# A change to a kernel

A Trainium2 kernel in Tile. Each change is traced through the code before it is run; then its result is given, and at the end why.

## The inputs

From the reference program:

~~~python
D_MODEL = 1024
BATCH = 1
SEQ = 1024
DEPTH = 1
ATT_HEADS = 8
ATT_KV_HEADS = 2
ATT_HEAD_DIM = 64
ATT_GROUP = ATT_HEADS // ATT_KV_HEADS
WINDOW = 128
ATT_BLOCK = 128
RET_HEADS = 4
RET_KEY_DIM = 128
RET_VAL_DIM = 256
RET_CHUNK = 128
D_FF = -(-8 * D_MODEL // (3 * 256)) * 256
EPS = 1e-6
ATT_Q_W = ATT_HEADS * ATT_HEAD_DIM
ATT_KV_W = ATT_KV_HEADS * ATT_HEAD_DIM
RET_QK_W = RET_HEADS * RET_KEY_DIM
RET_V_W = RET_HEADS * RET_VAL_DIM
IN_WIDTHS = (ATT_Q_W, ATT_KV_W, ATT_KV_W, RET_QK_W, RET_QK_W, RET_V_W, RET_V_W, D_MODEL, D_MODEL)
D_IN = sum(IN_WIDTHS)
kernel_name = "hybrid_swa_sink_alibi_retention_gated_swiglu"
_drawn_inputs = setup_inputs
def setup_inputs(seed: int = 0) -> dict:
    key = jax.random.key(seed)
    ks = jax.random.split(key, 16)
    f32 = jnp.float32
    def w(k, shape, fan_in):
        return jax.random.normal(k, shape, f32) * (fan_in ** -0.5)
    return {
        "x": jax.random.normal(ks[0], (BATCH, SEQ, D_MODEL), f32),
        "norm_mix": 1.0 + 0.02 * jax.random.normal(ks[1], (DEPTH, D_MODEL), f32),
        "w_in": w(ks[2], (DEPTH, D_MODEL, D_IN), D_MODEL),
        "att_sinks": 0.5 * jax.random.normal(ks[3], (DEPTH, ATT_HEADS), f32),
        "ret_gn_gain": 1.0 + 0.02 * jax.random.normal(ks[4], (DEPTH, RET_V_W), f32),
        "w_att_o": w(ks[5], (DEPTH, ATT_Q_W, D_MODEL), ATT_Q_W),
        "w_ret_o": w(ks[6], (DEPTH, RET_V_W, D_MODEL), RET_V_W),
        "w_out": w(ks[7], (DEPTH, D_MODEL, D_MODEL), D_MODEL),
        "norm_ffn": 1.0 + 0.02 * jax.random.normal(ks[8], (DEPTH, D_MODEL), f32),
        "w_gate": w(ks[9], (DEPTH, D_MODEL, D_FF), D_MODEL),
        "w_up": w(ks[10], (DEPTH, D_MODEL, D_FF), D_MODEL),
        "w_down": w(ks[11], (DEPTH, D_FF, D_MODEL), D_FF),
        "final_norm": 1.0 + 0.02 * jax.random.normal(ks[12], (D_MODEL,), f32),
    }
def setup_inputs(seed=0):
    import zlib
    import numpy as np
    out = dict(_drawn_inputs(seed))
    spreads = {}
    factors = {'norm_mix': 3.416,
     'att_sinks': 35.392,
     'ret_gn_gain': 8.0,
     'norm_ffn': 12.333,
     'final_norm': 8.352}
    for name, (base, spread) in spreads.items():
        noise = np.random.default_rng([zlib.crc32(name.encode()), seed]).standard_normal(out[name].shape)
        drawn = base * np.exp(spread * noise) if base else spread * noise
        out[name] = __import__('jax').numpy.asarray(drawn.astype(out[name].dtype))
    for name, factor in factors.items():
        out[name] = (out[name] * factor).astype(out[name].dtype)
    return out
~~~

## The kernel

This version passes the check below. Parts that the changes do not touch are left out, as marked.

~~~python
from contextlib import ExitStack
import numpy as np
import concourse.bass as bass
import concourse.tile as tile
from concourse import mybir
from concourse.masks import make_identity
from concourse._compat import with_exitstack
F32 = mybir.dt.float32
F32R = mybir.dt.float32r
AF = mybir.ActivationFunctionType
ALU = mybir.AluOpType
P = 128
S = 1024
D = 1024
FF = 2816
KD = D // P
NH = 2
HT = S // NH
NB = S // P
NF = FF // P
EPS = 1e-6
@with_exitstack
def trunk(ctx, tc, xT, gmix, gffn, ggn, gfin, sinks, w_in, w_rv, w_att_o, w_ret_o, w_out,
          w_gate, w_up, w_down, c_bias, c_bias0, c_mask, c_mT, c_dt, c_dq, c_dk, outT):
# ... lines 25 to 27 left out
    const = ctx.enter_context(tc.tile_pool(name="const", bufs=1))
    sm = ctx.enter_context(tc.tile_pool(name="sm", bufs=3))
    up = ctx.enter_context(tc.tile_pool(name="up", bufs=NSLOT))
    wst = ExitStack()
    wp = wst.enter_context(tc.tile_pool(name="wp", bufs=4))
    dr = ctx.enter_context(tc.tile_pool(name="dr", bufs=1, space=bass.MemoryType.DRAM))
    pj = ctx.enter_context(tc.tile_pool(name="pj", bufs=4, space=bass.MemoryType.PSUM))
    pa = ctx.enter_context(tc.tile_pool(name="pa", bufs=4, space=bass.MemoryType.PSUM))
    def ut(name, dt=F32):
        return up.tile([P, HT], dt, tag="u", name=name)
    def bank(name):
        return pj.tile([P, 512], F32, tag="pj", name=name)
    def abank(name):
        return pa.tile([P, 512], F32, tag="pa", name=name)
    def cload(src, name, pool=None, dt=F32):
        t = (pool or const).tile(list(src.shape), dt, name=name)
        nc.gpsimd.dma_start(t, src)
        return t
    gmix_s = const.tile([P, KD], F32, name="gmix_s")
    nc.scalar.dma_start(gmix_s, gmix)
    ident = const.tile([P, P], F32, name="ident")
    make_identity(nc, ident)
    ones = const.tile([P, 1], F32, name="ones")
    nc.gpsimd.memset(ones, 1.0)
    mhalf = const.tile([P, 4], F32, name="mhalf")
    nc.gpsimd.memset(mhalf, -0.5)
    d_m1 = dr.tile([KD, NH, P, HT], F32, name="d_m1")
# ... lines 55 to 61 stand in the diff
        nc.scalar.copy(out=hi, in_=raw)
        low(lo, raw, hi, eng)
    def wpart(w, a, b=1024, eng=None):
        hi, lo, raw, src = w
        c = slice(a, min(b, src.shape[1]))
        nc.sync.dma_start(raw[:, c], src[:, c])
        split(raw[:, c], hi[:, c], lo[:, c], eng)
    def wload(src, name, defer=False):
        if len(src.shape) == 3:
            src = src.rearrange("p k c -> p (k c)")
        n = src.shape[1]
        raw = wp.tile([P, 1024], F32, tag="raw", name=name + "_r", bufs=2)
        hi = wp.tile([P, 1024], F32R, tag="whi", name=name + "_h")
        lo = wp.tile([P, 1024], F32R, tag="wlo", name=name + "_l")
        w = hi, lo, raw, src
        if not defer:
            wpart(w, 0)
        return w
    def mm3(ps, wh, wl, xh, xl, start, stop):
        nc.tensor.matmul(ps, lhsT=wh, rhs=xh, start=start, stop=False)
        nc.tensor.matmul(ps, lhsT=wh, rhs=xl, start=False, stop=False)
        nc.tensor.matmul(ps, lhsT=wl, rhs=xh, start=False, stop=stop)
    def proj_half(w, X, half, nk, name):
        wh, wl = w[:2]
        ps = bank(name)
        for k in range(nk):
            c = slice(k * P, (k + 1) * P)
            xh, xl = X[k][half]
            mm3(ps, wh[:, c], wl[:, c], xh, xl, k == 0, k == nk - 1)
        return ps
    def gained(src, g, name):
        hi = ut(name + "_h", F32R)
        lo = ut(name + "_l", F32R)
        nc.scalar.activation(hi, src, AF.Copy, scale=g)
        nc.vector.scalar_tensor_tensor(out=lo, in0=src, scalar=g, in1=hi.bitcast(F32), op0=ALU.mult, op1=ALU.subtract)
        return hi, lo
    def square_acc(acc, src, first, name):
        if first:
            nc.scalar.activation(acc, src, AF.Square)
        else:
# ... lines 102 to 114 stand in the diff
        nc.gpsimd.tensor_tensor(out=r, in0=r, in1=mhalf[:, :nb], op=ALU.pow)
        return r
    def rstd_bcast(r, n, name, bank=bank):
        nb = n // P
        psb = bank(name + "_b")
        for t in range(nb):
            nc.tensor.matmul(psb[:, t * P:(t + 1) * P], lhsT=r[:, t:t + 1].broadcast_to([P, P]), rhs=ident,
                             start=True, stop=True)
        return psb[:, :n]
    xv = xT.rearrange("(k p) (h c) -> k h p c", p=P, h=NH)
    ov = outT.rearrange("(k p) c -> k p c", p=P)
    wz = const.tile([P, 256], mybir.dt.bfloat16, name="wz")
    nc.vector.memset(wz, 0.0)
    pw = abank("warm")
    for a in range(18):
        nc.tensor.matmul(pw[:, :256], lhsT=wz[:, :P], rhs=wz, start=True, stop=True)
    hT = [[None, None] for _ in range(KD)]
    bc1 = [wp.tile([P, HT], F32, name=f"bc1{a}", bufs=1) for a in range(NH)]
    rn = const.tile([P, NB], F32, name="rn")
    wk = wload(w_in[U_AK], "wak", defer=True)
    wv = wload(w_in[U_AV], "wav", defer=True)
    wpart(wk, 0, 256)
    xs = [[None, None] for _ in range(KD)]
    lastx = [None]
    def xload(k, half):
        t = ut(f"x{k}{half}")
        lastx[0] = nc.sync.dma_start(t, xv[k, half])
        xs[k][half] = t
        hT[k][half] = gained(t, gmix_s[:, k:k + 1], f"z{k}{half}")
    def kv_step(ps, w, k, half):
        c = slice(k * P, (k + 1) * P)
        xh, xl = hT[k][half]
        mm3(ps, w[0][:, c], w[1][:, c], xh, xl, k == 0, k == KD - 1)
    W = {}
    pk_, pv_, accs = [], [], []
    region = ExitStack()
    region.enter_context(tc.manual_schedule(engines={mybir.EngineType.SP}))
    for half in range(NH):
        pk_.append(bank(f"ak_p{half}"))
        pv_.append(abank(f"av_p{half}"))
        for k in range(KD):
# ... lines 156 to 166 left out
            else:
                kv_step(pv_[half], wv, k, half)
                if k == 5:
                    rr = [rstd_sum([accs[0]], HT, "rs10", rn[:, 0:4], abank)]
# ... lines 171 to 173 left out
        if half == 1:
            after = ExitStack()
            after.enter_context(tc.issue_after(getattr(lastx[0], "ins", lastx[0])))
            W["q", 0] = wload(w_in[U_AQ], "waq0")
            region.close()
        acc = ut(f"ssq{half}")
        for k in range(KD):
            square_acc(acc, xs[k][half], k == 0, f"sq{k}{half}")
        accs.append(acc)
    gffn_s = cload(gffn, "gffn_s")
    ggn_s = cload(ggn, "ggn_s")
    gfin_s = cload(gfin, "gfin_s")
    sink_s = cload(sinks, "sink_s")
    dk_s = cload(c_dk, "dk_s")
    def times_rstd(out, ps, half, scale=None):
        if scale is None:
# ... lines 190 to 193 left out
    def store(dst, t):
        nc.scalar.dma_start(dst, t)
# ... lines 196 to 203 left out
    with tc.tile_pool(name="kp", bufs=1) as kp:
# ... lines 205 to 262 left out
        def s1(i, half, n2):
# ... lines 264 to 268 left out
            for m in range(2):
# ... lines 270 to 272 left out
                lo = P if n == 0 else 0
# ... lines 274 to 293 left out
            js = slice(4 * n2, 4 * n2 + 4)
# ... lines 295 to 313 left out
        def s2(i, half, n2):
            pt = abank(f"pt{i}{half}{n2}")
            for c in range(4):
                cs = slice(c * P, (c + 1) * P)
                nc.tensor.transpose(pt[:, cs], U[i, half][2][n2][:, cs], ident)
            pair = []
            for d in range(2):
# ... lines 321 to 324 left out
                hi = ut(f"pmh{i}{half}{n2}{d}", F32R)
                lo = ut(f"pml{i}{half}{n2}{d}", F32R)
# ... lines 327 to 329 left out
        def s3(i, half, n2):
            if n2 == 0:
                att[i][half] = ut(f"ath{i}{half}", F32R), ut(f"atl{i}{half}", F32R)
            ah, al = att[i][half]
            po = abank(f"po{i}{half}{n2}")
            for m in range(2):
# ... lines 336 to 338 left out
                for d in ds_:
                    b = n - d
                    bs = slice((b % 4) * P, (b % 4 + 1) * P)
# ... lines 342 to 345 left out
            cs = slice(n2 * 256, (n2 + 1) * 256)
# ... lines 347 to 396 left out
        for half in range(NH):
# ... lines 398 to 405 left out
    RT = {}
# ... lines 407 to 411 left out
        ps = proj_half(W["r" + which, h], hT, half, KD, f"r{which}_p{h}{half}")
# ... lines 413 to 415 left out
    def rv_chunk(h, c2):
        if c2 == 0:
            W["rv", h] = [wload(w_rv[h, s], f"wrv{h}{s}") for s in range(2)]
        ps = bank(f"rv_p{h}{c2}")
        vh = ut(f"rvh{h}{c2}", F32R)
        vl = ut(f"rvl{h}{c2}", F32R)
        for cc in range(2):
            t = 2 * c2 + cc
            oc = slice(cc * 256, (cc + 1) * 256)
            tt = slice((t % 4) * P, (t % 4 + 1) * P)
            for kk in range(KD):
                wh, wl = W["rv", h][kk // 4][:2]
                c = slice((kk % 4) * 256, (kk % 4 + 1) * 256)
                xh, xl = hT[kk][t // 4]
# ... lines 430 to 439 left out
    def r1(h, half):
        qT, kT = RT["q", h, half], RT["k", h, half]
        pk = abank(f"pk{h}{half}")
        ps = abank(f"rs{h}{half}")
        for c in range(4):
            cs = slice(c * P, (c + 1) * P)
            nc.tensor.transpose(pk[:, cs], kT[:, cs], ident)
        for c in range(4):
            cs = slice(c * P, (c + 1) * P)
# ... lines 449 to 452 left out
        hl = ut(f"sTh{h}{half}", F32R), ut(f"sTl{h}{half}", F32R)
# ... lines 454 to 457 left out
        hl = ut(f"qdh{h}{half}", F32R), ut(f"qdl{h}{half}", F32R)
        split(qd, *hl)
        RT["qd", h, half] = hl
    def vch(h, c):
        vh, vl = RT["v", h, c // 2]
        cs = slice((c % 2) * 256, (c % 2 + 1) * 256)
        return vh[:, cs], vl[:, cs]
    def r2a(h, half):
        kh, kl = RT["kn", h, half]
        for c2 in range(2):
            pst = abank(f"rst{h}{half}{c2}")
            cs_ = [c for c in (4 * half + 2 * c2, 4 * half + 2 * c2 + 1) if c < NB - 1]
            for c in cs_:
                cs = slice((c % 4) * P, (c % 4 + 1) * P)
# ... lines 472 to 484 left out
    def r2b(h, half):
        sh, sl = RT["s", h, half]
        qh, ql = RT["qd", h, half]
        ys = []
        for c2 in range(2):
# ... lines 490 to 492 left out
            for cc in range(2):
                c = 4 * half + 2 * c2 + cc
                cs = slice((c % 4) * P, (c % 4 + 1) * P)
# ... lines 496 to 514 left out
    def r3(h, half):
        ys = RT["y", h, half]
        for f in range(2):
            pt = abank(f"yt{h}{half}{f}")
            for c in range(4):
                nc.tensor.transpose(pt[:, c * P:(c + 1) * P],
                                    ys[c // 2][:, (c % 2) * 256 + f * P:(c % 2) * 256 + (f + 1) * P], ident)
            t = ut(f"on{h}{f}{half}")
            nc.scalar.activation(t, pt, AF.Copy, scale=ggn_s[:, 2 * h + f:2 * h + f + 1])
            store(d_on[2 * h + f, half], t)
    ret = [[None, None] for _ in range(KD)]
    def rg_chunk(b, half):
        if half == 0:
            W["rg", b] = wload(w_in[U_RG + b], f"wrg{b}")
        ps = proj_half(W["rg", b], hT, half, KD, f"rg_p{b}{half}")
        on = ut(f"onr{b}{half}")
# ... lines 531 to 534 left out
        nc.vector.tensor_tensor(out=s, in0=s, in1=on, op=ALU.mult)
        hl = ut(f"reh{b}{half}", F32R), ut(f"rel{b}{half}", F32R)
        split(s, *hl)
        ret[b][half] = hl
    def proj_chunks(h):
        c = [lambda w=w, hf=hf: rqk_chunk(h, hf, w) for w in ("q", "k") for hf in range(NH)]
# ... lines 541 to 543 left out
    rest = [lambda b=b, hf=hf: rg_chunk(b, hf) for b in range(KD) for hf in range(NH)]
    for h in range(4):
# ... lines 546 to 549 left out
        for half in range(NH):
            r1(h, half)
            fl.pop(0)()
            r2a(h, half)
            fl.pop(0)()
            r2b(h, half)
            fl.pop(0)()
            if h == 3:
                fl.pop(0)()
            r3(h, half)
            if h < 3:
                fl.pop(0)()
    for f in rest[8:]:
        f()
    mT = [[None, None] for _ in range(KD)]
    for b in range(KD):
        w = wload(w_ret_o[b], f"wro{b}")
        for half in range(NH):
# ... lines 568 to 573 left out
            nc.vector.tensor_tensor(out=sg, in0=ps, in1=sg, op=ALU.mult)
            nc.vector.tensor_tensor(out=m1, in0=m1, in1=sg, op=ALU.add)
            hl = ut(f"mh{b}{half}", F32R), ut(f"ml{b}{half}", F32R)
            split(m1, *hl)
            mT[b][half] = hl
    gf_ = gffn_s
    hn = [[None, None] for _ in range(KD)]
    bc2 = [ut(f"bc2{half}") for half in range(NH)]
    accs2 = []
    x2t = [[None, None] for _ in range(KD)]
    WO = {}
    def wo_x(b, half):
        t = ut(f"x2{b}{half}")
        nc.sync.dma_start(t, xv[b, half])
        x2t[b][half] = t
    def wo_w(b, half):
        r = fraw(w_out[b].rearrange("p k c -> p (k c)"), f"wout{b}{half}_r")
        WO[b, half] = [fsplit(r[:, c:c + 512], f"wout{b}{half}{c}") for c in (0, 512)]
    def wo_mm(b, half):
        ps = bank(f"wo_p{b}{half}")
        for k in range(KD):
            wh, wl = WO[b, half][k // 4]
# ... lines 596 to 601 stand in the diff
        nc.vector.tensor_tensor(out=t, in0=WO.pop((b, half)), in1=t, op=ALU.add)
        store(d_x2[b, half], t)
        if b == 0:
            accs2.append([ut(f"ssq2{half}")])
        if b < KD - 2:
            square_acc(accs2[half][0], t, b == 0, f"sq2{b}{half}")
        else:
            accs2[half].append(ut(f"sq2{b}{half}"))
            nc.scalar.activation(accs2[half][-1], t, AF.Square)
    def normed(b, half):
        t = x2t[b][half]
        nc.vector.scalar_tensor_tensor(out=t, in0=t, scalar=gf_[:, b:b + 1], in1=bc2[half],
                                       op0=ALU.mult, op1=ALU.mult)
        hn[b][half] = t
    def bc2_store(half, r):
        nc.scalar.copy(out=bc2[half], in_=rstd_bcast(r, HT, f"rs2{half}"))
    NJ = KD // 2
    X7 = {q: [None] * NJ for q in ("b11", "b21", "b22", "t1", "t2", "t3", "t4")}
    def xhi(q, j, t):
        hl = ut(f"X{q}{j}h", F32R), ut(f"X{q}{j}l", F32R)
        nc.scalar.copy(out=hl[0], in_=t)
        X7[q][j] = hl
    def xlo(q, j, t):
        low(X7[q][j][1], t, X7[q][j][0])
    wst.close()
# ... lines 627 to 639 stand in the diff
        t = fr.tile([P, 512], F32, tag="fsum", name=name, bufs=4)
        nc.vector.tensor_tensor(out=t, in0=a, in1=b, op=ALU.add)
        return t
    E = mybir.EngineType
    manual = ExitStack()
    manual.enter_context(tc.manual_schedule(engines={E.DVE, E.Activation, E.Pool, E.SP}))
    steps, at = [], {}
    def ahead(k, f):
        at.setdefault(max(k, 0), []).append(f)
    for half in range(NH):
        for b in range(KD):
            k = len(steps)
            ahead(k - 3, lambda b=b, half=half: wo_x(b, half))
# ... lines 653 to 671 stand in the diff
        def raw(self, key):
            c = slice(0, 1024) if key[:2] == "ra" else slice(1024, 2048)
            self.s[key] = fraw(self.src[:, c], f"{self.name}_{key}")
        def cut(self, key, src):
            self.s[key] = fsplit(src, f"{self.name}_{key}")
        def add(self, key, a, b):
            self.s[key] = fsum(a, b, f"{self.name}_{key}")
        def done(self, r, c, t):
            if self.gate:
                s = ut(f"fs{self.p}{r}{c}") if (r, c) == (0, 0) else t
                nc.scalar.activation(s, t, AF.Silu)
                SIL[self.p, r, c] = s
# ... lines 684 to 690 stand in the diff
            b = {2: 1, 3: 5}.get(k, k)
            if get:
# ... lines 693 to 699 stand in the diff
            if k == 1:
                s["p1"] = ut(n + "_p1")
                nc.scalar.copy(out=s["p1"], in_=s["b", 1])
# ... lines 703 to 712 stand in the diff
                t = ut(f"{n}_c{k}")
                if k == 5:
                    tt(out=t, in0=s["m"], in1=s["b", 5], op=ALU.subtract)
                elif k == 4:
                    tt(out=t, in0=s["m"], in1=s["b", 4], op=ALU.add)
                else:
                    tt(out=t, in0=s["b", 5], in1=s["n"], op=ALU.subtract)
                self.done(r, c, t)
        def prep(self, k, rb):
            s = self.s
            if k == 1:
                self.cut("a11", s[rb][:, A11])
            elif k == 2:
                self.cut("a12", s[rb][:, A12])
            elif k == 6:
                self.cut("w2", s["s2"])
            elif k == 7:
                self.cut("w3", s["s3"])
            elif k == 5:
                self.cut("w1", s["s1"])
            elif k == 4:
# ... lines 734 to 736 left out
        def sums(self, k, rb):
            s = self.s
            if k == 1:
                self.add("s1", s["ra"][:, A21], s["ra"][:, A22])
            elif k == 2:
                self.add("s2", s["s1"], s[rb][:, A11])
            elif k == 3:
                self.add("s3", s["ra"][:, A21], s[rb][:, A11])
            else:
                self.add("s4", s["s2"], s[rb][:, A12])
    units = [Unit(w[p], f"f{k}{p}", p, k == "g") for p in range(NF // 2) for w, k in ((w_gate, "g"), (w_up, "u"))]
    NFILL, LEAD = 8, 6
    fsteps = []
    for i in range(NFILL):
        fsteps.append((units[i], 1))
        if i > 0:
            fsteps.append((units[i - 1], 2))
    fsteps.append((units[NFILL - 1], 2))
    for i, u in enumerate(units):
        fsteps += [(u, k) for k in ((6, 7, 5, 4, 3) if i < NFILL else (1, 6, 2, 7, 5, 4, 3))]
    for k, (u, q) in enumerate(fsteps, NWO):
        steps.append((lambda u=u, q=q: u.mm(q), lambda u=u, q=q: u.evac(q)))
        full = u not in units[:NFILL]
        rb = "rb" if full else "rc"
        if q == 1:
            ahead(k - LEAD - 3, lambda u=u: u.raw("rb"))
            if full:
                ahead(k - LEAD - 2, lambda u=u: u.raw("ra"))
                for d, i in ((1, 1), (0, 2), (-1, 3), (-3, 4)):
                    ahead(k - LEAD - d, lambda u=u, i=i: u.sums(i, "rb"))
        if q == 6 and not full:
            ahead(k - LEAD - 4, lambda u=u: u.raw("ra"))
            ahead(k - LEAD - 3, lambda u=u: u.raw("rc"))
            for d, i in ((2, 1), (1, 2), (0, 3), (-2, 4)):
                ahead(k - LEAD - d, lambda u=u, i=i: u.sums(i, "rc"))
        ahead(k - LEAD, lambda u=u, q=q, rb=rb: u.prep(q, "rb" if q in (1, 2) else rb))
    class Items:
        def __init__(self):
            self.l, self.due, self.i = [], [], 0
        def add(self, f):
            self.l.append(f)
        def split(self, q, j, t, d=2):
            n = len(self.l)
            self.due += [(n + d - 1, lambda: xhi(q, j, t())), (n + d + 1, lambda: xlo(q, j, t()))]
        def take(self, n):
            for _ in range(n):
                for f in [f for i, f in self.due if i <= self.i]:
                    f()
                self.due = [(i, f) for i, f in self.due if i > self.i]
                if self.l:
                    self.l.pop(0)()
# ... lines 788 to 792 left out
    for b in range(KD):
        late0.add(lambda b=b: normed(b, 0))
        late0.split("b21" if b % 2 else "b11", b // 2, lambda b=b: hn[b][0])
    T = [[[None] for _ in range(5)] for _ in range(NJ)]
    for j in range(NJ):
        e0, o0, e1, o1 = [lambda j=j, d=d, h=h: hn[2 * j + d][h] for h in range(NH) for d in range(2)]
        t1, t2, t3, t4 = [lambda j=j, i=i: T[j][i][0] for i in range(1, 5)]
        late1.add(lambda j=j: normed(2 * j, 1))
        late1.add(lambda j=j: normed(2 * j + 1, 1))
        late1.add(lambda j=j, a=e0, b=e1: tt2(T[j][1], None, a, b, ALU.subtract))
        late1.add(lambda j=j, a=o1, b=t1: tt2(T[j][2], f"t2_{j}", a, b, ALU.add))
        late1.split("t2", j, t2)
    for j in range(NJ):
        e0, o0, e1, o1 = [lambda j=j, d=d, h=h: hn[2 * j + d][h] for h in range(NH) for d in range(2)]
        t1, t2, t3, t4 = [lambda j=j, i=i: T[j][i][0] for i in range(1, 5)]
        late1.add(lambda j=j, a=e1, b=o1: tt2(T[j][3], None, a, b, ALU.subtract))
        late1.split("t3", j, t3)
        late1.split("t1", j, t1, 3)
    for j in range(NJ):
        e0, o0, e1, o1 = [lambda j=j, d=d, h=h: hn[2 * j + d][h] for h in range(NH) for d in range(2)]
        t1, t2, t3, t4 = [lambda j=j, i=i: T[j][i][0] for i in range(1, 5)]
# ... lines 814 to 960 stand in the diff
    dist = np.where(j <= i, i - j, i + P - j)
    bias = np.zeros((4, P, 2, P), np.float32)
    bias0 = np.zeros((4, P, 2, P), np.float32)
    for a in range(4):
        for g in range(2):
            slope = 2.0 ** -(4 * g + a + 1)
            bias[a, :, g] = -slope * dist
            bias0[a, :, g] = np.where(j <= i, -slope * dist, -1e30)
    mask = np.broadcast_to((j > i)[:, None, :], (P, 2, P)).astype(np.int32)
    mT = np.stack([(j >= i), (j < i)], 1).astype(np.float32)
    dt = np.zeros((P, 4, P), np.float32)
    dq = np.zeros((P, 4, P), np.float32)
# ... lines 973 to 981 left out
def _units(w, cols):
    k = w.shape[0] // P
    n = w.shape[1] // cols
    return w.reshape(k, P, n, cols).transpose(2, 1, 0, 3)
def _quads(w):
    k, n = w.shape[0] // (2 * P), w.shape[1] // (2 * P)
    q = w.reshape(k, 2, P, n, 2, P).transpose(3, 2, 4, 1, 0, 5)[:, :, ::-1]
    return q.reshape(n, P, 4 * k * P)
def _half_units(w, cols):
    u = _units(w, cols)
    n, _, k, _ = u.shape
    return u.reshape(n, P, 2, k // 2, cols).transpose(0, 2, 1, 3, 4)
def _layout(i):
    f = {k: np.asarray(v) for k, v in i.items()}
    W = f["w_in"][0]
# ... lines 997 to 999 left out
    win = np.concatenate([_units(m, P) for m in (ak, av, aq[:, perm], gr, ga, rq, rk, rg)])
    bias, bias0, mask, mT, dt, dq, dk = _consts()
    col = lambda v: v.reshape(-1, P).T
    return {
        "xT": f["x"].reshape(S, D).T,
        "gmix": col(f["norm_mix"][0]),
        "gffn": col(f["norm_ffn"][0]),
        "ggn": col(f["ret_gn_gain"][0]),
        "gfin": col(f["final_norm"]),
        "sinks": np.broadcast_to(f["att_sinks"], (P, 8)),
        "w_in": win,
        "w_rv": _half_units(rv, 256),
        "w_att_o": _units(f["w_att_o"][0][perm], P),
        "w_ret_o": _units(f["w_ret_o"][0], P),
# ... lines 1014 to 1020 stand in the diff
    import concourse.bacc as bacc
    from concourse.bass_utils import run_bass_kernel_spmd
    nc = bacc.Bacc("TRN2", target_bir_lowering=False, num_devices=1)
    arrays, args = {}, []
    for name, a in _layout(inputs).items():
        a = np.ascontiguousarray(a)
        arrays[f"in_{name}_dram"] = a
        args.append(nc.dram_tensor(f"in_{name}_dram", a.shape, mybir.dt.from_np(a.dtype), kind="ExternalInput").ap())
    out = nc.dram_tensor("out_0_dram", (D, S), F32, kind="ExternalOutput").ap()
    with tile.TileContext(nc) as tc:
        with tc.manual_schedule(engines={mybir.EngineType.PE}):
            trunk(tc, *args, out)
    r = run_bass_kernel_spmd(nc, [arrays], core_ids=[0])
    return np.ascontiguousarray(r.results[0]["out_0_dram"].T).reshape(1, S, D)
~~~

## The check

Each version is built for the chip and then run in the instruction-level simulator with its race detector on. The run must end, and the outputs must be finite and agree with the reference within bounds. A version can fail by a data race, a semaphore race, a deadlock, NaN or inf, wrong values, a read of memory that it has not written, or a refusal by the build. The simulator fills memory that was never written with NaN and refuses most reads of bytes that still belong to an earlier tile. Tile gives a tile its slot at its first write; tiles of one tag take their slots in the order in which the code first writes them, while other ready work may be reordered; a deadlock over slots is found when the kernel is built.

## Change 1, to the kernel above

~~~diff
--- before.py
+++ after.py
@@ -55,7 +55,8 @@
     d_gr = dr.tile([KD, NH, P, HT], F32, name="d_gr")
     d_on = dr.tile([KD, NH, P, HT], F32, name="d_on")
     d_x2 = dr.tile([KD, NH, P, HT], F32, name="d_x2")
-    d_a = dr.tile([NF, NH, P, HT], F32, name="d_a")
+    d_X = dr.tile([7, NF // 2, P, HT], F32, name="d_X")
+    d_S = dr.tile([2, KD // 2, P, NF // 2 * P], F32, name="d_S")
     def low(out, raw, hi, eng=None):
         (eng or nc.vector).tensor_tensor(out=out, in0=raw, in1=hi.bitcast(F32), op=ALU.subtract)
     def split(raw, hi, lo, eng=None):
@@ -102,13 +103,22 @@
             sq = ut(name)[:, :src.shape[1]]
             nc.scalar.activation(sq, src, AF.Square)
             nc.gpsimd.tensor_tensor(out=acc, in0=acc, in1=sq, op=ALU.add)
+    between = []
+    def tick():
+        if between:
+            between.pop(0)()
+    def rstd_mms(accs, n, name, bank=bank):
+        pss = bank(name + "_s")
+        return pss, [lambda t=t, a=a, acc=acc: nc.tensor.matmul(
+            pss[:, t:t + 1], lhsT=acc[:, t * P:(t + 1) * P], rhs=ones, start=a == 0, stop=a == len(accs) - 1,
+            skip_group_check=True) for t in range(n // P) for a, acc in enumerate(accs)]
     def rstd_sum(accs, n, name, r=None, bank=bank):
+        pss, mms = rstd_mms(accs, n, name, bank)
+        for f in mms:
+            f()
+        return rstd_end(pss, n, name, r)
+    def rstd_end(pss, n, name, r=None):
         nb = n // P
-        pss = bank(name + "_s")
-        for t in range(nb):
-            for a, acc in enumerate(accs):
-                nc.tensor.matmul(pss[:, t:t + 1], lhsT=acc[:, t * P:(t + 1) * P], rhs=ones,
-                                 start=a == 0, stop=a == len(accs) - 1)
         if r is None:
             r = sm.tile([P, 4], F32, tag="rstd", name=name + "_r")[:, :nb]
         nc.vector.tensor_scalar(out=r, in0=pss[:, :nb], scalar1=1.0 / D, scalar2=EPS, op0=ALU.mult, op1=ALU.add)
@@ -596,6 +606,8 @@
             c = slice(k % 4 * P, (k % 4 + 1) * P)
             xh, xl = mT[k][half]
             mm3(ps, wh[:, c], wl[:, c], xh, xl, k == 0, k == KD - 1)
+            tick()
+            tick()
         WO[b, half] = ps
     def wo_evac(b, half):
         t = x2t[b][half]
@@ -627,13 +639,16 @@
     fst = ExitStack()
     fr = fst.enter_context(tc.tile_pool(name="fr", bufs=1, reuse_waits="tile"))
     fw = fst.enter_context(tc.tile_pool(name="fw", bufs=1, reuse_waits="tile"))
+    fx = fst.enter_context(tc.tile_pool(name="fx", bufs=1, reuse_waits="tile"))
+    def wt(name):
+        return fx.tile([P, HT], F32, tag="wt", name=name, bufs=NWT)
     def fraw(src, name):
         t = fr.tile([P, 1024], F32, tag="fraw", name=name, bufs=4)
         nc.sync.dma_start(t, src)
         return t
     def fsplit(src, name):
-        hi = fw.tile([P, 512], F32R, tag="fwh", name=name + "_h", bufs=10)
-        lo = fw.tile([P, 512], F32R, tag="fwl", name=name + "_l", bufs=10)
+        hi = fw.tile([P, 512], F32R, tag="fwh", name=name + "_h", bufs=8)
+        lo = fw.tile([P, 512], F32R, tag="fwl", name=name + "_l", bufs=8)
         split(src, hi, lo)
         return hi, lo
     def fsum(a, b, name):
@@ -653,19 +668,38 @@
             ahead(k - 2, lambda b=b, half=half: wo_w(b, half))
             steps.append((lambda b=b, half=half: wo_mm(b, half), lambda b=b, half=half: wo_evac(b, half)))
     NWO = len(steps)
-    def product(ps, w, q, start, stop):
-        for j in range(NJ):
-            xh, xl = X7[q][j]
+    def product(ps, w, xs, start, stop):
+        for j, (xh, xl) in enumerate(xs):
             c = slice(j * P, (j + 1) * P)
-            nc.tensor.matmul(ps, lhsT=w[0][:, c], rhs=xh, start=start and j == 0, stop=False,
-                             skip_group_check=True)
-            nc.tensor.matmul(ps, lhsT=w[0][:, c], rhs=xl, start=False, stop=False, skip_group_check=True)
-            nc.tensor.matmul(ps, lhsT=w[1][:, c], rhs=xh, start=False, stop=stop and j == NJ - 1,
-                             skip_group_check=True)
+            for i, (a, x) in enumerate(((0, xh), (0, xl), (1, xh))):
+                nc.tensor.matmul(ps, lhsT=w[a][:, c], rhs=x, start=start and j == 0 and i == 0,
+                                 stop=stop and j == len(xs) - 1 and i == 2, skip_group_check=True)
+                tick()
     A21, A22 = slice(0, 512), slice(512, 1024)
     A11, A12 = A21, A22
-    SIL = {}
+    SIL, AT = {}, {}
     held, now = [], [0]
+    QN = ["b11", "b21", "t2", "t3", "t4", "t1", "b22"]
+    def keep(q, p, t, d):
+        held.append((now[0] + d, lambda: store(d_X[QN.index(q), p], t)))
+    def again(p):
+        t = ut(f"a0{p}")
+        nc.sync.dma_start(t, d_X[0, p])
+        AT[p, 0, 0] = t
+    def token_sums(p, i):
+        if i == 0:
+            t1, t3 = wt(f"a1{p}"), AT[p, 0, 1]
+            nc.vector.tensor_tensor(out=t1, in0=AT[p, 0, 0], in1=t3, op=ALU.subtract)
+            nc.vector.tensor_tensor(out=t3, in0=t3, in1=AT[p, 1, 1], op=ALU.subtract)
+            AT[p, "t1"] = t1
+            keep("t1", p, t1, 2)
+            keep("t3", p, t3, 2)
+        else:
+            t2, t4 = wt(f"a2{p}"), AT[p, 1, 0]
+            nc.vector.tensor_tensor(out=t2, in0=AT[p, 1, 1], in1=AT[p, "t1"], op=ALU.add)
+            nc.vector.tensor_tensor(out=t4, in0=t4, in1=t2, op=ALU.subtract)
+            keep("t2", p, t2, 2)
+            keep("t4", p, t4, 2)
     class Unit:
         def __init__(self, src, name, p, gate):
             self.src, self.name, self.p, self.gate, self.s = src, name, p, gate, {}
@@ -684,7 +718,14 @@
             else:
                 s = SIL.pop((self.p, r, c))
                 nc.vector.tensor_tensor(out=s, in0=t, in1=s, op=ALU.mult)
-                held.append((now[0] + 3, lambda: store(d_a[2 * self.p + r, c], s)))
+                AT[self.p, r, c] = s
+                if (r, c) == (1, 1) and 2 * self.p < NFILL:
+                    held.append((now[0], lambda: again(self.p)))
+                if (r, c) != (0, 1):
+                    keep({(0, 0): "b11", (1, 1): "b22", (1, 0): "b21"}[r, c], self.p, s, 3)
+                else:
+                    for i in range(2):
+                        held.append((now[0] + 1 + i, lambda i=i: token_sums(self.p, i)))
         def mm(self, k):
             s, n = self.s, self.name
             get = {1: bank, 6: abank, 7: abank, 5: bank, 4: abank}.get(k)
@@ -693,7 +734,7 @@
                 s["b", k] = get(f"{n}_{k}")
             w, q = {1: ("a11", "b11"), 2: ("a12", "b21"), 3: ("w4", "b22"), 4: ("a22", "t4"), 5: ("w1", "t1"),
                     6: ("w2", "t2"), 7: ("w3", "t3")}[k]
-            product(s["b", b], s[w], q, k not in (2, 3), True)
+            product(s["b", b], s[w], X7[q], k not in (2, 3), True)
         def evac(self, k):
             s, n = self.s, self.name
             tt = nc.vector.tensor_tensor
@@ -703,10 +744,10 @@
             elif k == 2:
                 self.done(0, 0, s["b", 1])
             elif k == 6:
-                s["n"] = ut(n + "_n")
+                s["n"] = s["p1"]
                 tt(out=s["n"], in0=s["b", 6], in1=s["p1"], op=ALU.subtract)
             elif k == 7:
-                s["m"] = ut(n + "_m")
+                s["m"] = wt(n + "_m")
                 tt(out=s["m"], in0=s["n"], in1=s["b", 7], op=ALU.add)
             else:
                 r, c = {5: (1, 1), 4: (1, 0), 3: (0, 1)}[k]
@@ -814,147 +855,232 @@
         late1.add(lambda j=j, a=o0, b=t2: tt2(T[j][4], None, a, b, ALU.subtract))
         late1.split("t4", j, t4)
         late1.split("b22", j, o1, 3)
-    r2 = [None, None]
+    NG, NM = NF // 2, KD // 2
+    PIECES = [range(0, 4), range(4, 8), range(8, 11)]
+    STAGES = list(zip((1, 2, 6, 7, 4, 5, 3), QN))
+    ND = len(steps)
+    XD = {q: [None] * NG for q in QN}
+    XR, DW, DB, SB = {}, {}, {}, {}
+    x2 = [[None, None] for _ in range(KD)]
+    blk = lambda i: slice(i * NG * P, (i + 1) * NG * P)
+    W21, W22, W11, W12 = [w_down[:, :, blk(i)] for i in range(4)]
+    def x_load(q, j):
+        if (q, j) == ("b11", NG - 1):
+            XR[q, j] = AT[j, 0, 0]
+            return
+        t = ut(f"r{q}{j}")
+        nc.sync.dma_start(t, d_X[QN.index(q), j])
+        XR[q, j] = t
+    def x_hi(q, j):
+        hl = ut(f"D{q}{j}h", F32R), ut(f"D{q}{j}l", F32R)
+        nc.scalar.copy(out=hl[0], in_=XR[q, j])
+        XD[q][j] = hl
+    def x_lo(q, j):
+        low(XD[q][j][1], XR.pop((q, j)), XD[q][j][0])
+    def dw_raw(k, m, pc):
+        js = PIECES[pc]
+        n = len(js) * P
+        c = slice(js[0] * P, js[0] * P + n)
+        a = fr.tile([P, 1024], F32, tag="fraw", name=f"dr{k}{m}{pc}", bufs=4)
+        src = {1: [W11], 2: [W12], 6: [W21, W22], 7: [W21, W11], 4: [W22], 5: [d_S[0]], 3: [d_S[1], W12]}[k]
+        for i, w in enumerate(src):
+            nc.sync.dma_start(a[:, i * 512:i * 512 + n], w[m, :, c])
+        r = [a[:, i * 512:i * 512 + n] for i in range(len(src))]
+        if k == 6:
+            b = fr.tile([P, 1024], F32, tag="fraw", name=f"ds{k}{m}{pc}", bufs=4)
+            nc.sync.dma_start(b[:, :n], W11[m, :, c])
+            r.append(b[:, :n])
+        DW[k, m, pc] = r
+    def dw_sum(k, m, pc):
+        r = DW[k, m, pc]
+        c = slice(PIECES[pc][0] * P, (PIECES[pc][-1] + 1) * P)
+        for i in range(1, len(r)):
+            t = fr.tile([P, 512], F32, tag="fsum", name=f"dt{k}{m}{pc}{i}", bufs=4)[:, :len(PIECES[pc]) * P]
+            nc.vector.tensor_tensor(out=t, in0=r[0], in1=r[i], op=ALU.add)
+            r[0] = t
+            if k == 6:
+                held.append((now[0] + 1, lambda i=i, t=t: store(d_S[i - 1, m, :, c], t)))
+    def dw_cut(k, m, pc):
+        r = DW.pop((k, m, pc))[0]
+        n = len(PIECES[pc]) * P
+        hi = fw.tile([P, 512], F32R, tag="fwh", name=f"dwh{k}{m}{pc}", bufs=8)[:, :n]
+        lo = fw.tile([P, 512], F32R, tag="fwl", name=f"dwl{k}{m}{pc}", bufs=8)[:, :n]
+        split(r, hi, lo)
+        SB[k, m, pc] = hi, lo
+    def d_mm(k, q, m, pc, cs):
+        b = {2: 1, 3: 5}.get(k, k)
+        if pc == 0 and k not in (2, 3):
+            DB[b, m] = (bank if b in (1, 5) else abank)(f"d{b}_{m}")
+        xs_ = [(h[:, cs], l[:, cs]) for h, l in (XD[q][j] for j in PIECES[pc])]
+        product(DB[b, m][:, cs], SB[k, m, pc], xs_, pc == 0 and k not in (2, 3), pc == 2)
+    def x2load(b, half):
+        t = ut(f"y{b}{half}")
+        nc.sync.dma_start(t, d_x2[b, half])
+        x2[b][half] = t
+    N_, acc3 = {}, [None, None]
+    def d_square(t, half):
+        if acc3[half] is None:
+            acc3[half] = ut(f"ssq3{half}")
+            square_acc(acc3[half], t, True, "")
+        else:
+            square_acc(acc3[half], t, False, f"sq3{half}")
+    def d_evac(k, m, cs):
+        tt = nc.vector.tensor_tensor
+        ps = DB[{2: 1, 3: 5}.get(k, k), m]
+        x11, x12, x21, x22 = x2[2 * m][0], x2[2 * m][1], x2[2 * m + 1][0], x2[2 * m + 1][1]
+        if k == 1:
+            N_[m] = ut(f"dn{m}")
+            nc.scalar.copy(out=N_[m], in_=ps)
+        elif k == 2:
+            tt(out=x11, in0=ps, in1=x11, op=ALU.add)
+            d_square(x11, 0)
+        elif k == 6:
+            tt(out=N_[m], in0=ps, in1=N_[m], op=ALU.subtract)
+            tt(out=x12, in0=x12, in1=N_[m], op=ALU.subtract)
+        elif k == 7:
+            tt(out=N_[m], in0=ps, in1=N_[m], op=ALU.add)
+            tt(out=x21, in0=x21, in1=N_[m], op=ALU.add)
+            tt(out=x22, in0=x22, in1=N_[m], op=ALU.add)
+        elif k == 4:
+            tt(out=x21, in0=ps, in1=x21, op=ALU.add)
+            d_square(x21, 0)
+        elif k == 5:
+            tt(out=x22, in0=x22, in1=ps, op=ALU.subtract)
+            d_square(x22, 1)
+        else:
+            tt(out=x12[:, cs], in0=ps[:, cs], in1=x12[:, cs], op=ALU.add)
+            if cs == FULL:
+                d_square(x12, 1)
+            else:
+                sq = ut(f"sq3l{m}{cs.start}")[:, :256]
+                nc.scalar.activation(sq, x12[:, cs], AF.Square)
+                sq3.setdefault(cs.start, []).append(sq)
+    FULL, LOW, HIGH = slice(0, HT), slice(0, 256), slice(256, HT)
+    sq3 = {}
+    for si, (k, q) in enumerate(STAGES):
+        runs = [(m, FULL) for m in range(NM)]
+        if k == 3:
+            runs = [(0, FULL), (1, FULL), (2, LOW), (3, LOW), (2, HIGH), (3, HIGH)]
+        for ri, (m, cs) in enumerate(runs):
+            for pc in range(3):
+                t = len(steps)
+                i = 3 * ri + pc
+                if cs != HIGH:
+                    ahead(t - LEAD - (3 if k == 6 else 2), lambda a=(k, m, pc): dw_raw(*a))
+                    ahead(t - LEAD - 1, lambda a=(k, m, pc): dw_sum(*a))
+                    ahead(t - LEAD, lambda a=(k, m, pc): dw_cut(*a))
+                if si + 1 < len(STAGES) and i < NG:
+                    nq = STAGES[si + 1][1]
+                    ahead(t, lambda a=(nq, i): x_load(*a))
+                    ahead(t + 2, lambda a=(nq, i): x_hi(*a))
+                    ahead(t + 3, lambda a=(nq, i): x_lo(*a))
+                if pc == 0:
+                    for b, half in {2: [(0, 0)], 6: [(0, 1)], 7: [(1, 0), (1, 1)]}.get(k, []):
+                        ahead(t - 1, lambda b=2 * m + b, half=half: x2load(b, half))
+                steps.append((lambda a=(k, q, m, pc, cs): d_mm(*a),
+                              (lambda a=(k, m, cs): d_evac(*a)) if pc == 2 else lambda: None))
+    for j in range(NG):
+        ahead(ND - 6 + j // 3, lambda j=j: x_load("b11", j))
+        ahead(ND - 5 + j // 3, lambda j=j: x_hi("b11", j))
+        ahead(ND - 4 + j // 3, lambda j=j: x_lo("b11", j))
+    def finish(psb, half, cs, bs, post=held):
+        n = cs.stop - cs.start
+        o = ut(f"o{bs[0]}{half}{cs.start}").rearrange("p (b c) -> p b c", c=n)
+        for d, b in enumerate(bs):
+            nc.vector.scalar_tensor_tensor(out=o[:, d], in0=x2[b][half][:, cs], scalar=gfin_s[:, b:b + 1],
+                                           in1=psb, op0=ALU.mult, op1=ALU.mult)
+        f = lambda: out_dma(nc.sync, o, half, cs, bs)
+        if post is None:
+            f()
+        else:
+            post.append((now[0] + 1, f))
+    def out_dma(eng, o, half, cs, bs):
+        step = bs[1] - bs[0] if len(bs) > 1 else 1
+        c0 = half * HT + cs.start
+        eng.dma_start(ov[bs[0]:bs[-1] + 1:step, :, c0:c0 + cs.stop - cs.start].rearrange("b p c -> p b c"), o[:, :len(bs)])
+    pre, post = {}, {}
+    def stats(k, accs, n, name, use, bank=bank, gap=1):
+        box = []
+        def q():
+            box.append(rstd_mms(accs(), n, name, bank))
+            between.extend(box[0][1])
+        def e():
+            while between:
+                tick()
+            box.append(rstd_end(box[0][0], n, name))
+        pre.setdefault(k, []).append(q)
+        post.setdefault(k, []).append(e)
+        post.setdefault(k + gap, []).append(lambda: use(box[1]))
+    stats(KD + 1, lambda: accs2[0], HT, "rs20", lambda r: bc2_store(0, r))
+    stats(NWO + 1, lambda: accs2[1], HT, "rs21", lambda r: bc2_store(1, r))
+    fin = []
+    def fin_half0(r):
+        psb = rstd_bcast(r, HT, "rs30", abank)
+        fin.extend([lambda b=b: finish(psb, 0, FULL, [b]) for b in range(KD)])
+    def fin_low(r):
+        psb = rstd_bcast(r, 256, "rs31", abank)
+        fin.extend([lambda b=b: finish(psb, 1, LOW, [b, b + 2]) for b in (0, 1, 4, 5)])
+    NL = len(steps)
+    K4 = ND + 5 * 12
+    stats(K4 + 3, lambda: [acc3[0]], HT, "rs30", fin_half0, abank)
+    stats(NL - 5, lambda: [acc3[1][:, LOW]] + sq3[0], 256, "rs31", fin_low, abank)
     for k, (mm, evac) in enumerate(steps):
         now[0] = k
         for f in at.get(k, []):
             f()
+        for f in pre.get(k, []):
+            f()
         mm()
         evac()
-        if k == KD + 1:
-            r2[0] = rstd_sum(accs2[0], HT, "rs20")
-        if k == KD + 2:
-            bc2_store(0, r2[0])
+        for f in post.get(k, []):
+            f()
         if k >= KD + 2:
             late0.take(3)
-        if k == NWO + 1:
-            r2[1] = rstd_sum(accs2[1], HT, "rs21")
-        if k == NWO + 2:
-            bc2_store(1, r2[1])
         if k >= NWO + 2:
             late1.take(3)
-        while held and (held[0][0] <= k or k == len(steps) - 1):
-            held.pop(0)[1]()
+        if fin and (k >= NL - 4 or k % 2):
+            fin.pop(0)()
+        due = [f for d, f in held if d <= k]
+        held[:] = [(d, f) for d, f in held if d > k]
+        for f in due:
+            f()
+    n = 256
+    ys = {}
+    for b in (3, 5, 7):
+        y = ut(f"fy{b}")[:, :n]
+        nc.scalar.activation(y, x2[b][1][:, HIGH], AF.Copy, scale=gfin_s[:, b:b + 1])
+        ys[b] = y
+    nb = n // P
+    sqs = [acc3[1][:, HIGH]] + sq3[256]
+    pss = [abank(f"rs3l{t}") for t in range(nb)]
+    r = sm.tile([P, 4], F32, tag="rstd", name="rs3l_r")[:, :nb]
+    for a, acc in enumerate(sqs):
+        for t in range(nb):
+            nc.tensor.matmul(pss[t][:, :1], lhsT=acc[:, t * P:(t + 1) * P], rhs=ones,
+                             start=a == 0, stop=a == len(sqs) - 1)
+    for t in range(nb):
+        nc.vector.tensor_scalar(out=r[:, t:t + 1], in0=pss[t][:, :1], scalar1=1.0 / D, scalar2=EPS,
+                                op0=ALU.mult, op1=ALU.add)
+    nc.gpsimd.tensor_tensor(out=r, in0=r, in1=mhalf[:, :nb], op=ALU.pow)
+    for f in fin:
+        f()
+    for _, f in held:
+        f()
+    psb = rstd_bcast(r, n, "rs3l", abank)
+    rb = ut("rb3")[:, :n]
+    nc.scalar.copy(out=rb, in_=psb)
+    finish(psb, 1, HIGH, [0, 2], None)
+    finish(psb, 1, HIGH, [4, 6], None)
+    finish(psb, 1, HIGH, [1], None)
+    for bs in ([3], [5, 7]):
+        o = ut(f"o3l{bs[0]}").rearrange("p (b c) -> p b c", b=2)
+        for d, b in enumerate(bs):
+            nc.gpsimd.tensor_tensor(out=o[:, d], in0=ys[b], in1=rb, op=ALU.mult)
+        out_dma(nc.scalar, o, 1, HIGH, bs)
     manual.close()
     fst.close()
-    ar = ctx.enter_context(tc.tile_pool(name="ar", bufs=8, reuse_waits="tile"))
-    wp = ctx.enter_context(tc.tile_pool(name="wp2", bufs=4, reuse_waits="tile"))
-    x2 = [[None, None] for _ in range(KD)]
-    def x2load(b, half):
-        t = ut(f"y{b}{half}")
-        nc.sync.dma_start(t, d_x2[b, half])
-        x2[b][half] = t
-    def aload(f, halves=range(NH)):
-        res = []
-        for half in halves:
-            t = ar.tile([P, HT], F32, tag="ar", name=f"ar{f}{half}", bufs=8)
-            nc.sync.dma_start(t, d_a[f, half])
-            hl = ut(f"fah{f}{half}", F32R), ut(f"fal{f}{half}", F32R)
-            split(t, *hl)
-            res.append(hl)
-        return res
-    def down(n_, w, aT, b, c0, n, name):
-        half = c0 // HT
-        cs = slice(c0 % HT, c0 % HT + n)
-        ps = abank(f"d_p{name}{b}{c0}")[:, :n]
-        for j in range(n_):
-            ah, al = aT[j][half]
-            wh, wl = w(j)
-            mm3(ps, wh, wl, ah[:, cs], al[:, cs], j == 0, j == n_ - 1)
-        t = x2[b][half][:, cs]
-        nc.vector.tensor_tensor(out=t, in0=ps, in1=t, op=ALU.add)
-        return t
-    def finish(psb, c0, n, b0, nb, dma=None):
-        half = c0 // HT
-        cs = slice(c0 % HT, c0 % HT + n)
-        o = ut(f"o{b0}{c0}").rearrange("p (b c) -> p b c", c=n)
-        for d in range(nb):
-            nc.vector.scalar_tensor_tensor(out=o[:, d], in0=x2[b0 + d][half][:, cs], scalar=gfin_s[:, b0 + d:b0 + d + 1],
-                                           in1=psb, op0=ALU.mult, op1=ALU.mult)
-        nc.sync.dma_start(ov[b0:b0 + nb, :, c0:c0 + n].rearrange("b p c -> p b c"), o[:, :nb])
-    f0 = 0
-    for size in GROUPS:
-        fs = list(range(f0, f0 + size))
-        f0 += size
-        if f0 == size:
-            aT = [aload(f, (0,)) + [None] for f in fs]
-            for half in range(NH):
-                for b in range(KD):
-                    w = wload(w_down[b, :, fs[0]:fs[-1] + 1, :], f"wd{f0}{b}{half}")
-                    x2load(b, half)
-                    down(size, lambda j: [x[:, j * P:(j + 1) * P] for x in w[:2]], aT, b, half * HT, HT, str(f0))
-                    if half == 0 and b < size:
-                        aT[b][1] = aload(fs[b], (1,))[0]
-            continue
-        aT = [aload(f) for f in fs]
-        if fs[-1] < NF - 1:
-            for b in range(KD):
-                w = wload(w_down[b, :, fs[0]:fs[-1] + 1, :], f"wd{f0}{b}")
-                for half in range(NH):
-                    down(size, lambda j: [x[:, j * P:(j + 1) * P] for x in w[:2]], aT, b, half * HT, HT, str(f0))
-            continue
-        wd = []
-        for f in fs:
-            raw, hi, lo = [wp.tile([P, 1024], F32 if g == "raw" else F32R, tag=g, name=f"wl{f}{g}", bufs=2 if g == "raw" else 4)
-                           for g in ("raw", "whi", "wlo")]
-            nc.sync.dma_start(raw.rearrange("p (b c) -> p b c", c=P), w_down[:, :, f, :].rearrange("b p c -> p b c"))
-            split(raw, hi, lo)
-            wd.append((hi, lo))
-        pend, late = None, []
-        for c0, n in ((0, HT), (HT, 256), (HT + 256, 256)):
-            acc = ut(f"ssq3{c0}")[:, :n]
-            sqs = [acc]
-            for b in range(KD):
-                t = down(size, lambda j: [x[:, b * P:(b + 1) * P] for x in wd[j][:2]], aT, b, c0, n, str(f0))
-                if b < KD - 2:
-                    square_acc(acc, t, b == 0, f"sq3{b}{c0}")
-                else:
-                    sq = ut(f"sq3{b}{c0}")[:, :n]
-                    nc.scalar.activation(sq, t, AF.Square)
-                    sqs.append(sq)
-                if pend and b == 3:
-                    pr = rstd_sum(pend[0], pend[2], f"rs3{pend[1]}")
-                if pend and b == 5:
-                    psb = rstd_bcast(pr, pend[2], f"rs3{pend[1]}")
-                    w = min(HT // pend[2], 2)
-                    late += [(psb, pend[1], pend[2], bb, w) for bb in range(0, KD, w)]
-                if late and b < KD - 1:
-                    finish(*late.pop(0))
-                    if late and n == HT:
-                        finish(*late.pop(0))
-            pend = sqs, c0, n
-        c0 = HT + 256
-        ys = []
-        for b in (5, 6, 7):
-            y = ut(f"fy{b}")[:, :n]
-            nc.scalar.activation(y, x2[b][NH - 1][:, HT - n:], AF.Copy, scale=gfin_s[:, b:b + 1])
-            ys.append(y)
-        nb = n // P
-        pss = [bank(f"rs3l{t}") for t in range(nb)]
-        r = sm.tile([P, 4], F32, tag="rstd", name="rs3l_r")[:, :nb]
-        for a, acc in enumerate(sqs):
-            for t in range(nb):
-                nc.tensor.matmul(pss[t][:, :1], lhsT=acc[:, t * P:(t + 1) * P], rhs=ones,
-                                 start=a == 0, stop=a == len(sqs) - 1)
-        for t in range(nb):
-            nc.vector.tensor_scalar(out=r[:, t:t + 1], in0=pss[t][:, :1], scalar1=1.0 / D, scalar2=EPS,
-                                    op0=ALU.mult, op1=ALU.add)
-        nc.gpsimd.tensor_tensor(out=r, in0=r, in1=mhalf[:, :nb], op=ALU.pow)
-        while late:
-            finish(*late.pop(0))
-        psb = rstd_bcast(r, n, f"rs3{c0}")
-        rb = ut("rb3")[:, :n]
-        nc.scalar.copy(out=rb, in_=psb)
-        finish(psb, c0, n, 0, 2)
-        finish(psb, c0, n, 2, 2)
-        finish(psb, c0, n, 4, 1)
-        for b0, w in ((5, 1), (6, 2)):
-            o = ut(f"o3l{b0}").rearrange("p (b c) -> p b c", b=2)
-            for d in range(w):
-                nc.gpsimd.tensor_tensor(out=o[:, d], in0=ys[b0 - 5 + d], in1=rb, op=ALU.mult)
-            nc.scalar.dma_start(ov[b0:b0 + w, :, c0:c0 + n].rearrange("b p c -> p b c"), o[:, :w])
 NSLOT = 70
-GROUPS = [7, 6, 6, 3]
+NWT = 4
 def _consts():
     i = np.arange(P)[:, None]
     j = np.arange(P)[None, :]
@@ -1014,7 +1140,7 @@
         "w_out": _units(f["w_out"][0], P),
         "w_gate": _quads(f["w_gate"][0]),
         "w_up": _quads(f["w_up"][0]),
-        "w_down": _units(f["w_down"][0], P),
+        "w_down": _quads(f["w_down"][0]),
         "c_bias": bias, "c_bias0": bias0, "c_mask": mask, "c_mT": mT, "c_dt": dt, "c_dq": dq, "c_dk": dk,
     }
 def kernel(**inputs):
~~~

### Trace

1. The diff, hunk by hunk.
 - DRAM: `d_a` is replaced by `d_X` (7×11 blocks) and `d_S` (2×4 rows of 1408).
 - `rstd_sum` is split into `rstd_mms` and `rstd_end`. `tick()` drains `between` inside `wo_mm` and `product`.
 - Pool `fx`, tag `wt`, 4 slots is new. Tags `fwh` and `fwl` go from 10 to 8.
 - `product` takes an operand list. `keep` and `token_sums` store seven operands, and `again` reloads `b11`. `n` reuses `p1`, and `m` moves to `wt`.
 - The old down phase is removed. A seven-stage Strassen down projection joins `steps`, using `bank` for k 1 and 5 and `abank` for 6, 7 and 4, with new tail code.
 - `w_down` is laid out by `_quads`.

2. Space. `fw` loses 2 tags × 2 slots × 2048 = 8192 bytes per partition, and `fx` adds 4 × 2048 = 8192. The sum live with `fst` is unchanged: up 143360, fr 16384 + 8192, fw 32768, fx 8192, plus the same constants. The later `ar` and `wp2` pools are gone. No growth.

3. Layout. `_quads` transposes to (n, P, column half, row half, k, P) and reverses the column half. The blocks are therefore A21, A22, A11, A12 of the transposed weight. For `w_down`, k = 11 and n = 4, so each row holds 5632 elements and `blk(i)` takes 1408. `W21, W22, W11, W12` match. Row block 2j+r meets unit p=j, row r; column block 2m+r meets `x2[2m+r]`. Agreed.

4. Is the algebra consistent with the gate/up phase? There t1=B11−B12, t2=B22+t1, t3=B12−B22, t4=B21−t2. `token_sums` computes exactly these from `AT`. The weights are: k=6 W21+W22+W11, k=7 W21+W11, k=5 `d_S[0]` = W21+W22, k=3 `d_S[1]`+W12, k=4 W22. The evacuations are x12 −= n, x21 += m, x22 += m, x21 += b4, x22 −= b5, x12 += b5 after k=3 accumulates. These mirror `Unit.evac`, including b5 being read before k=3 adds to it. Signs hold.

5. Are tiles overwritten before their store? With k=4 at step s, `b21` is due s+3. k=3 at s+1 puts `token_sums` at s+2 and s+3. At s+3 the `b21` store was appended first and runs first, and then t4 overwrites `AT[p,1,0]`. t3 overwrites (0,1), which is not stored as itself. Items appended while `due` runs go into the already filtered `held`, so none is lost.

6. `again(p)` covers p 0..3, whose (0,0) was computed during the fill. Pair 3's u7 runs step 2 last in the fill, its store follows three steps later, and its k=5 comes only after the other fill units. Written before read. For p ≥ 4, `AT[p,0,0]` is still the live tile.

7. Operand loads in the down phase. `x_load("b11", j)` runs at ND−6+j//3. j=9 runs at ND−3, and its store was near ND−16. j=10 takes `AT[10,0,0]`, set at ND−5. `b21` for p=10 is stored at ND+1 and loaded at ND+10. t1..t4 are stored by about ND+3 and loaded from ND+12 on. Within a stage, i=10 has its low part at stage+13 and is first used at stage+14 (piece 8..10). i=8 is ready at +11. Closed.

8. Slots of tag `u` (70). After the fill: 56 `X7` tiles and 8 `p1`. During u1, the up unit of pair 0: 56 + 7 `p1` + 3 `SIL` + the reloaded tile + one temporary = 68. Down start: `X7` shrinks 8 per step from ND−7 while the new operands grow about 6. Worst down stage: 22 old + 15 new + 3 raw + 16 `x2` + a few = about 61. Each release lies earlier in the order, so there is no cycle.

9. `fwh`/`fwl` with 8. A cut runs 6 steps ahead, so steps t..t+6 hold 7. In the last stage, cutting (3, LOW) piece 2 gives 1+3+3 = 7, and the HIGH runs reuse m=2,3. At the output-projection border, step NWO−3 asks for 3×2+4 = 10. The cut then waits for PE to finish the `wo_mm` of step NWO−3, whose weights are already cut, so PE needs nothing from ACT or DVE behind the waiting cut.

10. `fraw` (4). At k=6 each step takes two, read at t−9 and summed at t−7; the sum for τ+7 is coded before the load for τ+9, so two steps hold 4. At the 2→6 border 5 are wanted. SP waits for a cut of already loaded data one step later, which needs nothing from SP behind the blocked load. `wt`: m, a1 and a2 overlap to 3 at most. Both close.

11. PSUM. d1_0..3 fill all four `pj` banks from stage k=1 to k=2, and d5_0..3 from k=5 to k=3. Does anything else call `bank` then? rs20 and rs21 are at steps 9 and 17; rs30, rs31 and the tail pass `abank`, and d4 is evacuated before K4+3. Starting flags: `start` only at piece 0, j 0, i 0, and stages 2 and 3 continue the bank. The Trainium skill's PSUM page says engine reads leave the written bits alone, so the copy of p1 does no harm. Interleaved rstd matmuls sit in another bank and run column by column, so clearing bits for column 1 leaves finished column 0's data.

12. Statistics. acc3[0] is complete at ND+59 and used at ND+63. (3, LOW) evacuates at NL−7, before rs31 at NL−5. `fin_low` at NL−4 leaves four items for the four last steps. HIGH squares finish at NL−1, before the tail.

13. Output coverage. FULL half 0 does b 0..7. LOW pairs (0,2),(1,3),(4,6),(5,7). HIGH does 0,2,4,6,1,3,5,7, with `ys` for odd rows final after k=5. For rows 3, 5 and 7 GpSimd reads only `ys` and `rb`, both SBUF, while ScalarE copies `psb` out. DVE takes one PSUM input each time. The strided slice `bs[0]:bs[-1]+1:step` names two blocks for 0:3:2.

14. Weighing. No fault was found. The riskiest access is the in-place t4 after the delayed `b21` store, closed by the order of `held`; next are the 5-for-4 `fraw` border and the 8 weight slots, which wait but form no cycle. Repeated tile names such as `sq3{half}` and the stepped DRAM slice rest on the builder. The forecast is a pass.

Verdict before the run: it passes the check (chance of passing: 77 in 100).

### Result

The version passed the check.

## Why change 1 passed

A near version deadlocked:

~~~text
DeadlockException: Deadlock detected!
Tile dt6101_11636 (needed by I-11637, InstTensorTensor from kernel.py::899) is waiting for a slot of tag 'fsum' of pool 'fr' (bufs=4); all of that tag's slots are held by dt6011_11570, dt6012_11572, dt6021_11601, dt6022_11603.
Tile dr612_11640 (needed by I-11641, InstDMACopy from kernel.py::887) is waiting for a slot of tag 'fraw' of pool 'fr' (bufs=4); all of that tag's slots are held by dr610_11574, dr611_11605, ds610_11577, ds611_11608.
If the tiles on a line above must be live at the same time, raise bufs= for their tag or give some of them another tag.
  line 1156, in kernel: with tile.TileContext(nc) as tc:
~~~

From that version to this one:

~~~diff
--- before.py
+++ after.py
@@ -900,5 +900,5 @@
             r[0] = t
             if k == 6:
-                held.append((now[0] + 2, lambda i=i, t=t: store(d_S[i - 1, m, :, c], t)))
+                held.append((now[0] + 1, lambda i=i, t=t: store(d_S[i - 1, m, :, c], t)))
     def dw_cut(k, m, pc):
         r = DW.pop((k, m, pc))[0]
~~~

The tightest place is tag `fsum` (4 slots) during the k=6 sums, where `dw_sum` writes two tiles per step at t−7 and `store` reads both from the Activation queue. Sums for m=0 pieces 0, 1, 2 and m=1 piece 0 fall on ND+17, ND+18, ND+19, ND+20. At ND+20, `dt6101` needs a slot of `dt6011`.

With `now[0] + 1`, `dt6011` and `dt6012` are stored at the end of ND+19, before anything in ND+20. Only `dt6021` and `dt6022` are still held, so two slots come free.

With `now[0] + 2` that store comes at the end of ND+20. The message lists exactly `dt6011`, `dt6012`, `dt6021`, `dt6022` as holders. ND+20 is also the last piece of k=2, m=2, whose `d_evac` adds into `x11` on DVE and then squares it on Activation. Likely cycle: DVE stops at `dt6101`; the add is behind it; the Square waits for the add; the store that frees `dt6011` is behind the Square. The `dr612` line follows, since `dr610` is freed only by the stopped sum.

The deciding rule is that a slot is free only after its tile's last reader; the holders come from the message, with the queue order read from the code and its `manual_schedule`.

On a chip. No chip run of this version is shown, and a pass in the simulator leaves that open.

The trace in hindsight. The forecast was right. The recount agrees, for instance, on 10 weight slots wanted at NWO−3, 5 `fraw` tiles at the border into k=6, acc3[0] complete at ND+59 and four items for the last four steps. But the verdict left the deciding ring untested: step 2 counts `fsum` only as 8192 bytes and step 10 counts `fraw` and `wt`, never the 4 `fsum` slots against the delayed `d_S` stores. Steps 9 and 10 came closest by asking whether a wait points backward. Step 8's slot totals are estimates. The pass settles the name and stepped-slice doubts of step 14 for the build and the simulator only.

To carry over. When a store of a ring tile is deferred by steps in a manually ordered kernel, count the ring's slots up to the step of that store, and check whether anything ahead of the store on its queue waits for the engine that needs the slot.
